# A change to a kernel

A Trainium2 kernel in Tile for eight cores. Each change is traced through the code before it is run; then its result is given, and at the end why.

## The inputs

From the reference program:

~~~python
D_MODEL = 1024
BATCH = 1
SEQ = 1024
DEPTH = 1
HEAD_DIM = 64
N_HEADS_NA = 8
N_HEADS_DIL = 8
N_HEADS = N_HEADS_NA + N_HEADS_DIL
D_NA = N_HEADS_NA * HEAD_DIM
D_DIL = N_HEADS_DIL * HEAD_DIM
D_MIX = D_NA + D_DIL
D_FF = 2816
GRID_W = 64
NA_KH = 8
NA_KW = 16
NA_COL_BLOCK = 16
NA_COL_SPAN = 32
DIL_PATTERNS = ((128, 1), (512, 4), (2048, 16))
DIL_QBLOCK = 128
T5_BUCKETS = 32
T5_MAX_DIST = 1024
NORM_EPS = 1e-6
MASK_VALUE = -1e30
kernel_name = 'hybrid_na_dilated_macaron_layer'
_drawn_inputs = setup_float32
def setup_float32(seed: int = 0) -> dict:
    key = jax.random.key(0)
    ks = jax.random.split(key, 20)
    def nrm(k, shape, scale):
        return jax.random.normal(k, shape, jnp.float32) * scale
    def gain(k, shape):
        return 1.0 + 0.05 * jax.random.normal(k, shape, jnp.float32)
    return {
        'x': nrm(ks[0], (BATCH, SEQ, D_MODEL), 1.0),
        'ffn1_pre_g': gain(ks[1], (DEPTH, D_MODEL)),
        'ffn1_w_gate': nrm(ks[2], (DEPTH, D_MODEL, D_FF), D_MODEL ** -0.5),
        'ffn1_w_up': nrm(ks[3], (DEPTH, D_MODEL, D_FF), D_MODEL ** -0.5),
        'ffn1_w_down': nrm(ks[4], (DEPTH, D_FF, D_MODEL), D_FF ** -0.5),
        'ffn1_post_g': gain(ks[5], (DEPTH, D_MODEL)),
        'mix_pre_g': gain(ks[6], (DEPTH, D_MODEL)),
        'w_qkv': nrm(ks[7], (DEPTH, D_MODEL, 3 * D_MIX), D_MODEL ** -0.5),
        'na_rel_bias': nrm(ks[8], (DEPTH, N_HEADS_NA, 2 * NA_KH - 1, 2 * NA_KW - 1), 0.5),
        't5_rel_bias': nrm(ks[9], (N_HEADS_DIL, T5_BUCKETS), 0.5),
        'na_out_g': gain(ks[10], (DEPTH, D_NA)),
        'dil_out_g': gain(ks[11], (DEPTH, D_DIL)),
        'w_out': nrm(ks[12], (DEPTH, D_MIX, D_MODEL), D_MIX ** -0.5),
        'mix_post_g': gain(ks[13], (DEPTH, D_MODEL)),
        'ffn2_pre_g': gain(ks[14], (DEPTH, D_MODEL)),
        'ffn2_w_gate': nrm(ks[15], (DEPTH, D_MODEL, D_FF), D_MODEL ** -0.5),
        'ffn2_w_up': nrm(ks[16], (DEPTH, D_MODEL, D_FF), D_MODEL ** -0.5),
        'ffn2_w_down': nrm(ks[17], (DEPTH, D_FF, D_MODEL), D_FF ** -0.5),
        'ffn2_post_g': gain(ks[18], (DEPTH, D_MODEL)),
    }
def setup_float32(seed=0):
    import zlib
    import numpy as np
    out = dict(_drawn_inputs(seed))
    spreads = {}
    factors = {'ffn2_post_g': 3.675}
    for name, (base, spread) in spreads.items():
        noise = np.random.default_rng([zlib.crc32(name.encode()), seed]).standard_normal(out[name].shape)
        drawn = base * np.exp(spread * noise) if base else spread * noise
        out[name] = jnp.asarray(drawn.astype(out[name].dtype))
    for name, factor in factors.items():
        out[name] = (out[name] * factor).astype(out[name].dtype)
    return out
def setup_inputs():
    return {k: jnp.asarray(v).astype(jnp.bfloat16) for k, v in setup_float32(0).items()}
~~~

## The kernel

This version passes the check below. Parts that the changes do not touch are left out, as marked.

~~~python
import math
import numpy as np
import ml_dtypes
import concourse.bass as bass
from concourse import mybir
from concourse.libnrt import PhysicalAddress, get_dma_mask_from_physical, logical_to_physical_core_id
BF = mybir.dt.bfloat16
F32 = mybir.dt.float32
ALU = mybir.AluOpType
AF = mybir.ActivationFunctionType
AX = mybir.AxisListType
GRP = [list(range(8))]
NF = 11
EPS = 1e-6
NEG = -1e30
WCH = [2, 3, 3, 3]
WD2 = [4, 4, 3]
WD2T = ["wq00", "wq01", "wq02"]
ALL3 = ("core_a", "core_b", "hbm")
K0 = (0, 8, 24, 32)
DELTA = (0, -8, -8, -16)
ZLEN = 1088
def input_shard_spec():
    return {
        "ffn1_w_gate": (None, None, "hbm"),
        "ffn1_w_up": (None, None, "hbm"),
        "ffn1_w_down": (None, "hbm", None),
        "ffn2_w_gate": (None, None, "hbm"),
        "ffn2_w_up": (None, None, "hbm"),
        "ffn2_w_down": (None, "hbm", None),
        "na_rel_bias": (None, ALL3, None, None),
        "t5_rel_bias": (ALL3, None),
    }
def _bucket(rel):
    n = abs(rel)
    if n < 8:
        b = n
    else:
        b = min(8 + int(np.float32(np.log(np.float32(n) / np.float32(8))) / np.float32(math.log(128)) * np.float32(8)), 15)
    return (16 if rel > 0 else 0) + b
def _bf(a):
    return np.ascontiguousarray(a).astype(ml_dtypes.bfloat16)
def _consts():
    c = {}
    c["ident"] = np.eye(128, dtype=np.float32)
    oh = np.zeros((33, ZLEN), np.float32)
    for u in range(383):
        off = u - 191
        oh[_bucket(off) if abs(off) <= 64 else 32, u] = 1
    for u in range(191):
        off = u - 95
        oh[_bucket(off * 4) if abs(off) <= 64 else 32, 383 + u] = 1
    for u in range(511):
        d = u - 255
        oh[_bucket(d * 4) if d % 4 == 0 else 32, 574 + u] = 1
    oh[32, 1085:] = 1
    c["oh"] = oh
    mk = np.zeros((128, 34), np.float32)
    for p in range(128):
        cb, i, cc = p // 32, p // 16 % 2, p % 16
        st = min(max(16 * cb + cc - 8, 0), 48)
        kc = K0[cb] + np.arange(32)
        mk[127 - p, :32][(kc < st) | (kc >= st + 16)] = NEG
        mk[127 - p, 32 if i else 33] = NEG
    c = {k: _bf(v) for k, v in c.items()}
    c["maskf"] = mk
    return c
SYNC = mybir.DependencyInfo(mybir.DependencyClass.Sync, mybir.DependencyReason.DATA)
G_F1PRE, G_MIXPRE, G_OUT, G_F2PRE, G_F1POST, G_MIXPOST = 0, 8, 16, 24, 32, 40
def kernel(tc, ins, outs):
    nc = tc.nc
    with tc.sbuf_pool(name="sb", bufs=1) as pool, \
            tc.tile_pool(name="dram", bufs=1, space=bass.MemoryType.DRAM) as dpool, \
            tc.psum_pool(name="ps", bufs=1, reuse_waits="tile") as psum:
        with tc.manual_schedule():
            Kernel(tc, nc, pool, dpool, psum, ins, outs).run()
class Post:
    def __init__(self, k, ps, rcv, xb, gp, gn, mul, xob, h):
        self.k, self.ps, self.rcv, self.xb, self.gp, self.gn, self.mul, self.xob, self.h = \
            k, ps, rcv, xb, gp, gn, mul, xob, h
    def gain(self, c):
        return self.k.gcolb[:, c:c + 8].unsqueeze(2).broadcast_to([128, 8, 64])
    def row(self, r):
        return r[:].unsqueeze(1).broadcast_to([128, 8, 64])
    def tile(self, name):
        return self.k.sb([128, 8, 64], BF, name, bufs=2)
    def square(self, ap):
        self.sq = self.tile("psq")
        self.k.nc.scalar.activation(self.sq[:], ap, AF.Square)
    def s1(self):
        self.s1a()
        self.s1b()
    def s1a(self):
        nc = self.k.nc
        y = self.ps
        if self.rcv is not None:
            yt = self.tile("py")
            nc.vector.tensor_tensor(yt[:], self.ps, self.rcv, op=ALU.add)
            y = yt[:]
        self.square(y)
        self.y = y
    def s1b(self):
        self.yg = self.tile("pyg")
        self.k.nc.vector.tensor_tensor(self.yg[:], self.y, self.gain(self.gp), op=ALU.mult)
    def mm(self, ps):
        k, nc = self.k, self.k.nc
        for c in range(8):
            nc.tensor.matmul(ps, lhsT=k.C["ones"][:], rhs=self.sq[:, c, :], start=(c == 0), stop=(c == 7),
                             skip_group_check=True)
        self.s = ps
    def pow(self, mul):
        k, nc = self.k, self.k.nc
        v = k.sb([128, 64], F32, "pv", bufs=2)
        nc.scalar.activation(v[:], self.s, AF.Ln, scale=mul / 1024, bias=k.eps[:, 0:1] if mul == 1.0 else k.eps[:, 1:2])
        r = k.sb([128, 64], BF, "prr", bufs=2)
        nc.scalar.activation(r[:], v[:], AF.Exp, scale=-0.5)
        return r
    def s2(self):
        self.s2a()
        self.s2b()
    def s2a(self):
        self.r2 = self.pow(1.0 / self.mul)
    def s2b(self):
        nc, r = self.k.nc, self.r2
        self.t = self.tile("pt")
        nc.vector.tensor_tensor(self.t[:], self.yg[:], self.row(r), op=ALU.mult)
        nc.vector.tensor_tensor(self.xob, self.t[:], self.xb, op=ALU.add)
        self.square(self.xob)
        self.xg = self.tile("pxg")
        nc.vector.tensor_tensor(self.xg[:], self.xob, self.gain(self.gn), op=ALU.mult)
    def s3(self):
        r = self.pow(1.0)
        self.k.nc.vector.tensor_tensor(self.h, self.xg[:], self.row(r), op=ALU.mult)
class Kernel:
    def __init__(self, tc, nc, pool, dpool, psum, ins, outs):
        self.tc, self.nc, self.pool, self.dpool, self.psum = tc, nc, pool, dpool, psum
        self.ins, self.outs = ins, outs
        self.chain, self.skews = [], []
        self.turn, self.turn2, self.nrot = 0, 0, 4
    def sb(self, shape, dt, name, bufs=1, tag=None):
        return self.pool.tile(shape, dt, name=name, tag=tag or name, bufs=bufs)
    def bk(self, bank, shape, dt, name):
        return self.psum.tile(shape, dt, name=name, offset=2048 * bank, bufs=1)
    def b1(self, shape, dt, name):
        self.turn += 1
        return self.bk(self.turn % self.nrot, shape, dt, name)
    def b2(self, shape, dt, name):
        self.turn2 += 1
        return self.bk(4 + 2 * (self.turn2 % 2), shape, dt, name)
    def fill(self, n, bank, cols=512):
        t = self.bk(bank, [128, 512], F32, "fill")
        for _ in range(n):
            self.mm(t[:, 0:cols], self.zero[:], self.zero[:].unsqueeze(1).broadcast_to([128, cols // 128, 128]), True)
    def mm(self, out, lhsT, rhs, start=False, stop=True):
        self.nc.tensor.matmul(out, lhsT=lhsT, rhs=rhs, start=start, stop=stop, skip_group_check=True)
    def load(self, out, in_, depth=3, after=None):
        h = self.nc.sync.dma_start(out=out, in_=in_)
        if len(self.chain) >= depth:
            self.tc.add_manual_dep(h.ins, self.chain[-depth].ins.name, SYNC, reason="load depth")
        if after is not None:
            self.tc.add_manual_dep(h.ins, after.ins.name, SYNC, reason="load behind a send")
        self.chain.append(h)
    def run(self):
        self.setup()
        self.load_ffn1()
        self.load_mix()
        self.pre1()
        self.ffn1()
        self.attention()
        self.outproj()
        self.ffn2()
    def const(self, k, eng, tag=None, bufs=1):
        v = self.consts[k]
        d = self.nc.inline_tensor(v, "const_" + k)
        t = self.sb(list(v.shape), F32 if k[-1] == "f" else BF, "c_" + k, tag=tag, bufs=bufs)
        eng.dma_start(out=t[:], in_=d[:, :])
        self.C[k] = t
    def setup(self):
        nc, ins = self.nc, self.ins
# ... lines 180 to 192 left out
        nc.vector.memset(self.zero[:], 0.0)
        self.fill(12, 7)
        self.mhalf = self.sb([128, 64], F32, "mhalf")
        nc.gpsimd.memset(self.mhalf[:], -0.5)
# ... lines 197 to 199 left out
    def setup_late(self):
        nc, ins = self.nc, self.ins
# ... lines 202 to 204 left out
        g.dma_start(out=t5[0:32, :], in_=ins["t5_rel_bias"][0].rearrange("(a b) -> a b", b=1))
        self.const("oh", g, tag="oT")
        rrow = self.sb([1, 512], BF, "rrow")
        g.memset(rrow[:], 0.0)
# ... lines 209 to 212 left out
        at = 0
# ... lines 214 to 217 left out
    def perms(self):
        nc, I = self.nc, self.C["ident"]
        for n, dt in (("ones", BF), ("pna", BF), ("pdil", BF), ("flip", BF), ("flipd", BF), ("pairf", F32)):
            self.C[n] = self.sb([128, 128], dt, "c_" + n)
        C = self.C
        cp = nc.vector.tensor_copy
# ... lines 224 to 232 left out
    def wtile(self, i, key, j, k):
        return self.sb([128, 8, k * 128], BF, "w%s%d_%d" % (key, i, j), tag="w%s%d" % (key, j))
    def load_gu(self, i, chunks, after=None, depth=3):
        W = self.W.setdefault(i, {"g": [], "u": [], "d": []})
        for j in chunks:
            k, at = WCH[j], sum(WCH[:j])
            for key, n in (("g", "gate"), ("u", "up")):
                t = self.wtile(i, key, j, k)
                src = self.ins["ffn%d_w_%s" % (i, n)][0, :, at * 128:(at + k) * 128]
                self.load(t[:], src.rearrange("(c p) f -> p c f", p=128), after=after, depth=depth)
                after = None
                W[key].append(t)
    def load_d(self, i, chunks, tags, js, after=None, depth=3):
        for j in js:
            k, at = chunks[j], sum(chunks[:j])
            t = self.sb([128, k, 1024], BF, "wd%d_%d" % (i, j), tag=tags[j])
            self.load(t[:], self.ins["ffn%d_w_down" % i][0, at * 128:(at + k) * 128, :].rearrange("(c p) f -> p c f", p=128),
                      after=after, depth=depth)
            after = None
            self.W[i]["d"].append(t)
    def load_ffn1(self):
        self.W = {}
        self.load_gu(1, range(4))
        self.load_d(1, WCH, ["wd%d" % j for j in range(4)], range(4))
    def load_mix(self):
        self.wqkv = []
        src = self.ins["w_qkv"][0].rearrange("(c p) f -> p c f", p=128)
        for t in range(3):
            w = self.sb([128, 8, 512], BF, "wq0%d" % t)
            for h in range(4):
                c = slice(2 * h, 2 * h + 2)
                self.load(w[:, c, :], src[:, c, bass.ds((self.pid & 1) * 512 + t * 1024, 512)], depth=4)
            self.wqkv.append(w)
    def load_out(self, after):
        self.wout = self.sb([128, 8, 1024], BF, "wout")
        src = self.ins["w_out"][0].rearrange("(c p) f -> p c f", p=128)
        for c in range(8):
            self.load(self.wout[:, c], src[:, c], depth=2, after=after)
            after = None
    def rstd(self, ss, n, mul, w=1):
        nc = self.nc
        v = self.sb([128, w], F32, "v%d" % w, bufs=2)
        nc.vector.tensor_scalar(v[:], ss, mul / n, mul * EPS, op0=ALU.mult, op1=ALU.add)
        r = self.sb([128, w], F32, "r%d" % w, bufs=2)
        nc.gpsimd.tensor_tensor(r[:], v[:], self.mhalf[:, 0:w], op=ALU.pow)
        return r
    def gains(self, rows, at):
        n = rows.shape[0]
        gp = self.b1([128, n], BF, "gp")
        self.nc.tensor.transpose(gp[:], rows[:], self.C["ident"][0:n, 0:n])
        if at == G_F1PRE:
            self.nc.vector.tensor_copy(self.gcol[:, at:at + n], gp[:])
        else:
            self.nc.vector.tensor_copy(self.gcolb[:, at:at + n], gp[:])
    def pre1(self):
# ... lines 288 to 290 left out
        ss = self.sb([128, 2], F32, "ss1")
        junk = [self.sb([128, 1024], BF, "junk%d" % t, tag=("oT", "on")[t]) for t in range(2)]
        nc.scalar.activation(junk[0][:], self.x2b[:, 0, :], AF.Square, accum_out=ss[:, 0:1])
        nc.vector.scalar_tensor_tensor(junk[1][:], self.x2b[:, 1, :], 1.0, self.x2b[:, 1, :], op0=ALU.mult, op1=ALU.mult,
                                       accum_out=ss[:, 1:2])
        diag = []
        for t in range(2):
# ... lines 298 to 302 left out
            if t == 0:
                self.gains(self.rows1, G_F1PRE)
        self.fill(3, 7)
        self.setup_late()
        for t in range(2):
            dst = self.xn[:, :, 2 * t:2 * t + 2]
            for h in range(2):
                ps = self.b1([128, 4, 128], F32, "tps")
                for c in range(4):
                    at = (4 * h + c) * 128
                    self.mm(ps[:, c, :], self.x2b[:, t, at:at + 128], diag[t][:], c == 0)
                pv = ps[:].rearrange("p c (b k) -> p c b k", b=2)
                if h == 0:
                    nc.vector.tensor_tensor(dst[:, 0:4], pv, g[:, 0:4].unsqueeze(2).unsqueeze(3).broadcast_to([128, 4, 2, 64]),
                                            op=ALU.mult)
                else:
                    for c in range(4):
                        nc.scalar.activation(dst[:, 4 + c], pv[:, c], AF.Copy, scale=g[:, 4 + c:5 + c])
            self.fill(1 - t, 7)
        nc.scalar.preload_act_table(AF.Silu)
    def residual(self):
        nc = self.nc
        self.gains(self.rows, G_MIXPRE)
        ps = self.b2([128, 8, 128], BF, "xps")
        for c in range(8):
            nc.tensor.transpose(ps[:, c, :], self.x2b[:, 0, c * 128:(c + 1) * 128], self.C["ident"][:])
        nc.vector.tensor_copy(self.xT[:].rearrange("p b c k -> p c b k"), ps[:].rearrange("p c (b k) -> p c b k", b=2))
    def pair_send(self, cc, dst, src, sem):
        for arm in self.tc.SwitchCoreId([mybir.EngineType.Pool], n=128):
            pd = logical_to_physical_core_id(arm.logical ^ 1, arm.node_id_4, trn_type="TRN2")
            pa = PhysicalAddress.from_phys(pd)
            m = get_dma_mask_from_physical(int(arm) % 128, pd)
            h = cc.remote_dma(dst, src, remote_sem=sem, pid=pa.pnc, routing_id=pa.rid, dma_engine_mask=m)
        cc.wait_inc(sem, bin(m).count("1"), acquire=[dst])
        return h
    def a2a(self, cc, pairs, sem):
        inc = 0
        for d, s in pairs:
            inc += cc.remote_dma_broadcast_einops(d, s, remote_sem=sem, rearrange="R p S f -> S p R f")
        cc.wait_inc(sem, inc, acquire=[d for d, _ in pairs])
        return cc.last_trigger
    def pair_block(self, outs, n=2):
        return self.tc.collective(replica_groups=GRP, shared_outs=outs, sems=n, alternate_barrier_sems=True)
    def act_mul(self, ps, hT, f):
        nc = self.nc
        sg = self.sb([128, 256], F32, "sg", bufs=2)
        nc.scalar.activation(sg[:], ps[:, 0, :], AF.Silu)
        nc.vector.tensor_tensor(hT[:, f, :], ps[:, 1, :], sg[:], op=ALU.mult)
    def gu_mm(self, ps, W, f, rhs, cols, first):
        j, k = [(j, k) for j, n in enumerate(WCH) for k in range(n)][f]
        for t, key in enumerate("gu"):
            for c in range(8):
                self.mm(ps[:, t, cols], W[key][j][:, c, k * 128:(k + 1) * 128], rhs(c),
                        first and t == 0 and c == 0, c == 7)
    def gate_up(self, i, xn, hooks={}, hT=None, f0=0):
        if hT is None:
            hT = self.sb([128, NF, 256], BF, "hT")
        for f in range(f0, NF):
            if f in hooks:
                hooks[f]()
            ps = self.b1([128, 2, 256], F32, "gu")
            self.gu_mm(ps, self.W[i], f, (lambda c: xn[:, c]) if i == 1 else (lambda c: xn[:, :, c, :]), slice(0, 256), True)
            self.act_mul(ps, hT, f)
        return hT
    def down_T(self, ps, hT, col, hooks={}):
        for f in range(NF):
            j, k = [(j, k) for j, n in enumerate(WCH) for k in range(n)][f]
            w = self.W[1]["d"][j]
            if f in hooks:
                hooks[f]()
            for c in range(8):
                self.mm(ps[:, c, :], w[:, k, c * 128:(c + 1) * 128], hT[:, f, col:col + 64],
                        f == 0 and c == 0, f == NF - 1)
    def down_L(self, ps, hT, col):
        for f in range(NF):
            j, k = [(j, k) for j, n in enumerate(WD2) for k in range(n)][f]
            w = self.W[2]["d"][j]
            for h in range(2):
                self.mm(ps[64 * h:64 * h + 64, :], hT[:, f, col:col + 64], w[:, k, h * 512:(h + 1) * 512],
                        f == 0, f == NF - 1)
    def evac2(self, dst, src):
        self.nc.vector.tensor_copy(dst[:, 0:256], src[:, 0:256])
        self.nc.scalar.copy(dst[:, 256:512], src[:, 256:512])
    def ffn1(self):
# ... lines 387 to 391 left out
        P = [Post(self, None, rcv[:, a].rearrange("p (c k) -> p c k", c=8), self.xT[:, a],
                  G_F1POST, G_MIXPRE, 0.25, self.x1b[:, a], h[:, a]) for a in range(2)]
        def part(a, hooks={}):
            ps = self.bk(4 + 2 * a, [128, 8, 64], F32, "D%d" % a)
            self.down_T(ps, hT, 128 + 64 * a, hooks)
            self.evac2(snd[:, a], ps[:].rearrange("p c k -> p (c k)"))
            self.pair_send(cc, rcv[:, a], snd[:, a], cc.sems[a])
        def own(a, hooks={}):
            ps = self.bk(5 + 2 * a, [128, 8, 64], F32, "E%d" % a)
            P[a].ps = ps[:]
            self.down_T(ps, hT, 64 * a, hooks)
        def mid1():
            P[0].mm(sps[:, 0])
            P[0].s2()
        def mid2():
            P[0].mm(sps[:, 1])
            P[0].s3()
            self.load_out(self.pair_send(cc, h[:, 2], h[:, 0], cc.sems[2]))
        with self.pair_block([rcv[:, 0], rcv[:, 1], h[:, 2]], 3) as cc:
            hT = self.gate_up(1, self.xn, {1: self.bias_z, 2: self.bias_store, 3: self.perms, 4: self.residual, **{f: self.bias_skew for f in range(5, 10)}})
            self.nc.scalar.preload_act_table_set("natural_log_exp_and_others")
            part(0)
            own(0)
            sps = self.bk(4, [128, 2, 64], F32, "sps")
            P[0].s1()
            part(1, {8: mid1})
            own(1, {6: mid2})
        sps2 = self.bk(5, [128, 2, 64], F32, "sps2")
        self.qkv(h, P[1], sps2)
    def bias_z(self):
        nc, C, t5 = self.nc, self.C, self.t5
        zps = self.b2([1, 1024], F32, "zps")
        zps2 = self.b2([1, 64], F32, "zps2")
        for a in (0, 512):
            nc.tensor.matmul(zps[:, a:a + 512], lhsT=t5[:], rhs=C["oh"][:, a:a + 512], start=True, stop=True)
        nc.tensor.matmul(zps2[:], lhsT=t5[:], rhs=C["oh"][:, 1024:], start=True, stop=True)
        self.zrow = self.sb([1, ZLEN], BF, "zrow", tag="on")
        nc.vector.tensor_copy(self.zrow[:, 0:1024], zps[:])
        nc.vector.tensor_copy(self.zrow[:, 1024:], zps2[:])
    def bias_store(self):
        zd = self.dpool.tile([1, ZLEN], BF, name="zd")
        self.nc.gpsimd.dma_start(out=zd[:], in_=self.zrow[:])
        rd = self.dpool.tile([1, 512], BF, name="rd")
        self.nc.gpsimd.dma_start(out=rd[:], in_=self.rrow[:])
        self.zt, self.rt = zd[:].tensor, rd[:].tensor
# ... lines 437 to 452 left out
        for _ in range(3):
# ... lines 454 to 471 left out
    def qkv(self, h, P1, sps):
        nc = self.nc
        low = slice(0, 64)
        snd = [self.sb([128, 8, 256], BF, "snd%d" % t, tag=("xn", "hT", "sndv")[t]) for t in range(3)]
        r1 = self.sb([128, 3, 1024], BF, "qk1", tag="wd1")
# ... lines 477 to 490 left out
        ps = {}
        def mms(t, a, cols, rhs, first, hook=None):
            if first:
                ps[t] = [self.b1([128, 2, 128], F32, "qkvps") for _ in range(2)]
            for j in range(4):
                if j == 2 and hook:
                    hook()
                for c in range(8):
                    self.mm(ps[t][j // 2][:, j % 2, cols], self.wqkv[t][:, c, j * 128:(j + 1) * 128], rhs(c),
                            first and j % 2 == 0 and c == 0, c == 7)
        def evac(t, a):
            sc = 0.125 if t == 0 else 1.0
            for js in range(2):
                for par in range(2):
                    src = ps[t][js][64 * par:64 * par + 64].rearrange("p j (b k) -> p j b k", b=2)
                    dst = snd[t][low, 4 * js:4 * js + 4].rearrange("p (j e) (b a k) -> p e a j b k", e=2, b=2, a=2)[:, par, a]
                    if js == 0:
                        nc.vector.tensor_scalar(dst, src, sc, None, op0=ALU.mult)
                    else:
                        nc.scalar.activation(dst, src, AF.Copy, scale=sc)
        def both(t, hook=None):
            mms(t, 0, slice(0, 128), lambda c: h[:, 0::2, c, :], True, hook)
        def mid1():
            P1.mm(sps[:, 0])
            P1.s2()
        def mid2():
            P1.mm(sps[:, 1])
            P1.s3()
        with self.tc.collective(replica_groups=GRP, shared_outs=[h[:, 3]] + rcv, sems=4) as cc:
            P1.s1()
            mms(0, 0, slice(0, 64), lambda c: h[:, 0, c, :], True)
            mms(0, 0, slice(64, 128), lambda c: h[:, 2, c, :], False, mid1)
            evac(0, 0)
            both(1)
            mid2()
            self.pair_send(cc, h[:, 3], h[:, 1], cc.sems[3])
            self.bias_sum()
            evac(1, 0)
            both(2)
            evac(2, 0)
            for ts in ((0, 1), (2,)):
                for t in ts:
                    mms(t, 1, slice(0, 64), lambda c: h[:, 1, c, :], True)
                for t in ts:
                    mms(t, 1, slice(64, 128), lambda c: h[:, 3, c, :], False)
                    evac(t, 1)
                    self.after_qkv = self.a2a(cc, [(rcv[t], snd[t][low])], cc.sems[t])
        nc.gpsimd.memset(self.kz[1][64:128], 0.0)
        self.rcv = rcv
    def arrange_na(self):
        nc = self.nc
        q, k = self.rcv[0][:, 0::2, :], self.rcv[1][:, 0::2, :]
        low = slice(0, 64)
        kd = self.kz[0][low].rearrange("p (r b) k -> p r (b k)", b=2)
        src = q.rearrange("p r (b i cb cc) -> p r b i cb cc", b=2, i=2, cb=4)
        dst = self.qz[0][low].rearrange("p (r b) (cb i cc) -> p r b i cb cc", b=2, cb=4, i=2)
        for b in range(2):
            nc.vector.tensor_copy(dst[:, 0, b], src[:, 0, b])
        for r in range(0, 4, 2):
            nc.vector.tensor_copy(kd[:, r:r + 2], k[:, r:r + 2])
        def rest():
            for b in range(2):
                for i in range(2):
                    nc.vector.tensor_copy(dst[:, 1:4, b, i], src[:, 1:4, b, i])
        return rest
    def arrange_dil(self):
        g = self.nc.gpsimd
        low = slice(0, 64)
        self.kc = self.sb([128, 4, 256], BF, "kc", tag="sndv")
        g.memset(self.kc[64:128], 0.0)
# ... lines 561 to 568 left out
    def v_na_layout(self):
# ... lines 570 to 573 left out
        for h in range(2):
            ps = self.b1([128, 4, 4, 64], BF, "vps")
            for b in range(4):
                for cb in range(4):
# ... lines 578 to 582 left out
            if h == 0:
                nc.vector.tensor_copy(self.v_na[:, 0:4], ps[:])
            else:
                nc.scalar.copy(self.v_na[:, 4:7], ps[:, 0:3])
                nc.scalar.copy(self.v_na[0:64, 7], ps[0:64, 3])
    def v_dil_layout(self):
# ... lines 589 to 592 left out
        vg = self.vd.rearrange("p a k -> p (a k)").rearrange("p (y g) -> p y g", g=4)
        ps = self.b1([128, 8, 64], BF, "vps")
        for t in range(8):
            nc.tensor.transpose(ps[:, t, :], self.vd[:, t, :], hi)
# ... lines 597 to 600 left out
        nc.gpsimd.tensor_copy(self.v_mix[64:128, 1:8, :], self.v_c[64:128, 0:7, :])
        ps = self.b1([128, 8, 64], BF, "vps")
        for b in range(2):
            for g in range(4):
                nc.tensor.transpose(ps[:, 4 * b + g, :], vg[:, b * 128:(b + 1) * 128, g], hi)
        nc.scalar.copy(self.v_cls, ps[:])
    def softmax(self, S, P, L, n):
        nc = self.nc
        nm = self.sb([128, 1], F32, "nm", bufs=4)
        den = self.sb([128, 1], F32, "den", bufs=4)
        nc.vector.reduce_max(nm[:], S, axis=AX.X, negate=True)
        nc.scalar.activation(P, S, AF.Exp, bias=nm[:], accum_out=den[:])
        return den
    def inverse(self, den):
        rd = self.sb([128, 1], F32, "rd", bufs=4)
        self.nc.vector.reciprocal(rd[:], den[:])
        return rd
    def na_scores(self, T):
        nc, C = self.nc, self.C
        q = self.qz[0][:, T, :]
        kr = self.kz[0].rearrange("p a (i c) -> p (a i) c", i=2)
        s = min(max(2 * T - 4, 0), 8)
        n = 9 if 2 <= T <= 5 else 8
        N = self.b2([128, 512], F32, "N")
        a = s - 2 * T + 6
        bias = self.nti[:] if n == 9 else self.nte[:, a:a + 8, :]
        for cb in range(4):
            self.mm(N[32 * cb:32 * cb + 32, 0:n * 32], q[:, 32 * cb:32 * cb + 32], kr[:, s:s + n, K0[cb]:K0[cb] + 32], True)
        yield
        self.mm(N[:, 0:n * 32], C["flip"][:], bias.rearrange("p a b -> p (a b)"))
        yield
        P = self.PN[T % 3]
        rd = self.softmax(N[:, 0:n * 32], P[:, 0:n * 32], n * 32, 0)
        self.ahead.append((P, rd, n, s))
    def na_flip(self, T, P, rd, n, s):
        nc = self.nc
        nb = 3 if n == 9 else 2
        PT = self.b1([128, 3, 128], BF, "PT")
        for i in range(nb):
            nc.tensor.transpose(PT[:, i, :], P[:, i * 128:(i + 1) * 128], self.C["ident"][:])
        PS = self.sb([128, 3, 128], BF, "PSn", bufs=2)
        nc.vector.tensor_copy(PS[:, 0:nb], PT[:, 0:nb])
        return T, PS, self.inverse(rd), nb, s
    def na_values(self, T, PS, rd, nb, s):
        nc = self.nc
        O = self.b1([128, 64], F32, "O")
        for j in range(nb):
            for cb in range(4):
                self.mm(O[32 * cb:32 * cb + 32, :], PS[:, j, 32 * cb:32 * cb + 32], self.v_na[:, (s + 4 * j) // 2, cb, :], j == 0)
        yield
        nc.scalar.activation(self.osnd[:, 0, T, :], O[:], AF.Copy, scale=rd[:])
    def dil_scores(self, T):
        nc, C = self.nc, self.C
        q = self.qz[1][:, T, :]
        kT = self.kz[1].rearrange("p a b -> p (a b)")
        kg = self.kc
        S = self.b2([128, 1024], F32, "S")
        y0, y1 = max(0, 32 * T - 64), min(256, 32 * T + 96)
        L = y1 - y0
        yp = y0 - (32 * T - 64)
        for g in range(4):
            self.mm(S[32 * g:32 * g + 32, 256:512], q[:, 32 * g:32 * g + 32], kg[:, g, :], True)
        for g in range(4):
            self.mm(S[32 * g:32 * g + 32, 512:512 + L], q[:, 32 * g:32 * g + 32], kg[:, g, y0:y1], True)
        yield
        self.mm(S[:, 0:256], C["flipd"][:], self.bt1[:, 1 if T == 0 else 2 if T == 7 else 0, :])
        self.mm(S[:, 256:512], C["flip"][:], self.bt3[:, 224 - 32 * T:480 - 32 * T])
        self.mm(S[:, 512:512 + L], C["flip"][:], self.bt2[:, yp:yp + L])
        if T < 7:
            self.mm(S[:, 0:64], q, kT[:, 128 * T + 128:128 * T + 192])
        if T > 0:
            self.mm(S[:, 64:128], q, kT[:, 128 * T - 64:128 * T])
        self.mm(S[:, 128:256], q, kT[:, 128 * T:128 * T + 128])
        yield
        P = self.sb([128, 672], BF, "P", bufs=3)
# ... lines 676 to 678 left out
    def dil_flip(self, T, P, rd):
        nc = self.nc
        PT = self.b1([128, 4, 128], BF, "PT")
        for i, a in enumerate((128, 0, 256, 384)):
            nc.tensor.transpose(PT[:, i, :], P[:, a:a + 128], self.C["ident"][:])
        PS = self.sb([128, 4, 128], BF, "PSd", bufs=2)
        nc.vector.tensor_copy(PS[:], PT[:])
        return T, PS, self.inverse(rd)
    def dil_values(self, T, PS, rd):
        nc = self.nc
        O = self.b1([128, 64], F32, "O")
        for b in range(2):
            for g in range(4):
                self.mm(O[32 * g:32 * g + 32, :], PS[:, 2 + b, 32 * g:32 * g + 32], self.v_cls[:, 4 * b + g, :], b == 0)
        yield
        self.mm(O[:], PS[:, 0, :], self.v_c[:, T, :])
        self.mm(O[:], PS[:, 1, :], self.v_mix[:, T, :])
        nc.scalar.activation(self.osnd[:, 1, T, :], O[:], AF.Copy, scale=rd[:])
    def attention(self):
        nc = self.nc
        self.om = self.sb([128, 2, 8, 64], BF, "om")
        items = [(n, T) for n in range(2) for T in range(8)]
        score, flip, value = (self.na_scores, self.dil_scores), (self.na_flip, self.dil_flip), (self.na_values, self.dil_values)
        self.nrot = 3
        rest = self.arrange_na()
        self.fill(4, 7)
        self.ahead = []
        for T in range(2):
            list(score[0](T))
        self.fill(2, 7)
        rest()
        self.load_gu(2, range(3), after=self.after_qkv)
        self.load_gu(2, [3], depth=2)
        self.load_d(2, WD2, WD2T, [0], depth=2)
        self.gL = self.sb([128, 512], BF, "gL")
        for h in range(2):
            nc.sync.dma_start(out=self.gL[64 * h:64 * h + 64, :],
                              in_=self.ins["ffn2_post_g"][0:1, h * 512:(h + 1) * 512].partition_broadcast(64))
        with self.tc.collective(replica_groups=GRP, shared_outs=[self.om[:, 0], self.om[:, 1]], sems=2) as cc:
            done = []
            for i in range(16):
                work = []
                if i < 14:
                    m, U = items[i + 2]
                    work.append(score[m](U))
                for _ in range(2 if i == 14 else i >= 2 and i < 15):
                    m, args = done.pop(0)
                    work.append(value[m](*args))
                for g in work + work[:i < 14]:
                    next(g, None)
                for g in work[::-1] if i < 14 else work:
                    list(g)
                if i == 9:
                    self.nrot = 4
                n, T = items[i]
                done.append((n, flip[n](T, *self.ahead.pop(0))))
                if i == 0:
                    self.v_na_layout()
                if i == 1:
                    self.arrange_dil()
                if i == 5:
                    self.v_dil_layout()
                if i == 9:
                    self.a2a(cc, [(self.om[:, 0], self.osnd[:, 0])], cc.sems[0])
                if i == 11:
                    self.out_square(0)
                if i == 12:
                    self.out_rstd()
                if i == 13:
                    self.out_scale(0)
                if i < 9:
                    self.fill(1, 3, 256)
                if i == 14:
                    self.out_flip(0)
                    self.fill(1, 7, 256)
            self.oT = self.sb([128, 8, 128], BF, "oT")
            self.out_gain(0)
            for m, args in done:
                list(value[m](*args))
            self.a2a(cc, [(self.om[:, 1], self.osnd[:, 1])], cc.sems[1])
    def out_square(self, n):
        junk = self.sb([128, 512], BF, "psq", bufs=2)
        self.ov = self.sb([128, 3], F32, "v1", bufs=2)
        self.nc.scalar.activation(junk[:], self.om[:, n].rearrange("p r e -> p (r e)"), AF.Square, accum_out=self.ov[:, 0:1])
    def out_rstd(self):
        v = self.ov
        self.nc.scalar.activation(v[:, 1:2], v[:, 0:1], AF.Ln, scale=1.0 / 512, bias=self.eps[:, 0:1])
        self.nc.scalar.activation(v[:, 2:3], v[:, 1:2], AF.Exp, scale=-0.5)
    def out_scale(self, n):
        self.on = self.sb([128, 512], BF, "on%d" % n, tag="on")
        self.nc.vector.tensor_scalar(self.on[:], self.om[:, n].rearrange("p r e -> p (r e)"), self.ov[:, 2:3], None,
                                     op0=ALU.mult)
    def out_flip(self, n):
        ps = self.flips = [self.b1([128, 2, 128], BF, "tps") for _ in range(2)]
        for c in range(4):
            self.nc.tensor.transpose(ps[c // 2][:, c % 2, :], self.on[:, c * 128:(c + 1) * 128],
                                     self.C[("pna", "pdil")[n]][:])
    def out_gain(self, n):
        for h in range(2):
            a, c = G_OUT + 4 * n + 2 * h, 4 * n + 2 * h
            self.nc.vector.tensor_tensor(self.oT[:, c:c + 2, :], self.flips[h][:],
                                         self.gcolb[:, a:a + 2].unsqueeze(2).broadcast_to([128, 2, 128]), op=ALU.mult)
    def outproj(self):
        ps = [self.bk(4 + a, [128, 8, 64], F32, "mixps%d" % a) for a in range(2)]
        sps = [self.bk(6, [128, 4, 64], F32, "sps%d" % a) for a in range(1)][0]
        self.nrot = 4
        def proj(a, cs):
            for c in cs:
                for o in range(8):
                    self.mm(ps[a][:, o, :], self.wout[:, c, o * 128:(o + 1) * 128], self.oT[:, c, 64 * a:64 * a + 64],
                            c == 0 and o == 0, c == 7)
        proj(0, range(4))
        self.out_square(1)
        self.out_rstd()
        self.out_scale(1)
        proj(1, range(3))
        self.out_flip(1)
        self.out_gain(1)
        proj(1, range(3, 4))
        self.fill(1, 7)
        x2b = self.x2 = self.sb([128, 2, 8, 64], BF, "x2b_", tag="h1")
        xn = self.xn = self.sb([128, 4, 8, 64], BF, "xn2", tag="xn")
        P = [Post(self, ps[a][:], None, self.x1b[:, a], G_MIXPOST, G_F2PRE, 1.0, x2b[:, a], xn[:, a]) for a in range(2)]
        hT = self.hT2 = self.sb([128, NF, 256], BF, "hT2", tag="hT")
        self.NS = NS = 4
        with self.pair_block([xn[:, 2], xn[:, 3]]) as cc:
            proj(0, range(4, 8))
            P[0].s1()
            proj(1, range(4, 6))
            P[0].mm(sps[:, 0])
            proj(1, range(6, 8))
            P[0].s2a()
            P[1].s1a()
            P[0].s2b()
            P[1].s1b()
            P[1].mm(sps[:, 1])
            self.fill(2, 7)
            P[0].mm(sps[:, 2])
            self.fill(3, 7)
            P[0].s3()
            h = self.pair_send(cc, xn[:, 2], xn[:, 0], cc.sems[0])
            P[1].s2a()
            P[1].s2b()
            gu = [self.b1([128, 2, 128], F32, "gu") for _ in range(NS)]
            for f in range(NS):
                self.gu_mm(gu[f], self.W[2], f, lambda c: xn[:, 0, c, :], slice(0, 64), True)
                if f == 2:
                    P[1].mm(sps[:, 3])
            P[1].s3()
            self.nc.scalar.preload_act_table(AF.Silu)
            self.pair_send(cc, xn[:, 3], xn[:, 1], cc.sems[1])
            self.load_d(2, WD2, WD2T, [1, 2], after=h)
            self.tail_consts()
            for f in range(NS):
                self.gu_mm(gu[f], self.W[2], f, lambda c: xn[:, 2, c, :], slice(64, 128), False)
                self.act_half(gu[f], 0, f)
    def act_half(self, ps, a, f):
        nc = self.nc
        sg = self.sb([128, 128], F32, "sg", bufs=2)
        nc.scalar.activation(sg[:], ps[:, 0, :], AF.Silu)
        nc.vector.tensor_tensor(self.hT2[:, f, 128 * a:128 * a + 128], ps[:, 1, :], sg[:], op=ALU.mult)
    def gate_up_half(self, a, f0, hooks):
        for f in range(f0, NF):
            if f in hooks:
                hooks[f]()
            ps = self.b1([128, 2, 128], F32, "gu")
            self.gu_mm(ps, self.W[2], f, lambda c: self.xn[:, a::2, c, :], slice(0, 128), True)
            self.act_half(ps, a, f)
    def x2_natural(self, a):
        ps = self.bk(4 + a, [128, 512], BF, "x2ps")
        tr = self.nc.tensor.transpose
        I = self.C["ident"][:]
        if a == 0:
            for j in range(4):
                for h in range(2):
                    tr(ps[64 * h:64 * h + 64, j * 128:(j + 1) * 128], self.x2[:, 0, 4 * h + j, :], I)
        else:
            for g in range(2):
                for j in range(2):
                    at = 256 * g + 128 * j
                    for q in range(4):
                        tr(ps[32 * q:32 * q + 32, at:at + 128], self.x2[:, 1, 2 * q + j, 32 * g:32 * g + 32], I)
        self.nc.vector.tensor_copy(self.x2L[:, a], ps[:])
    def tail_consts(self):
        nc = self.nc
        q = self.C["quadf"] = self.sb([128, 128], F32, "c_quadf", tag="bt1")
        p = self.C["pairf"]
        nc.gpsimd.tensor_tensor(q[:, 0:32], p[:, 0:32], p[:, 32:64], op=ALU.add)
        for h in range(1, 4):
            nc.gpsimd.tensor_copy(q[:, 32 * h:32 * h + 32], q[:, 0:32])
        self.gQ = self.sb([128, 256], BF, "gQ", tag="bt23")
        for h in range(4):
            nc.sync.dma_start(out=self.gQ[32 * h:32 * h + 32, :],
                              in_=self.ins["ffn2_post_g"][0:1, h * 256:(h + 1) * 256].partition_broadcast(32))
    def down_Q(self, ps, hT, col, fs):
        for f in fs:
            j, k = [(j, k) for j, n in enumerate(WD2) for k in range(n)][f]
            w = self.W[2]["d"][j]
            for q in range(4):
                self.mm(ps[32 * q:32 * q + 32], hT[:, f, col:col + 32], w[:, k, q * 256:(q + 1) * 256], f == 0, f == NF - 1)
    def to_rank0(self, cc, every, sem):
        for arm in self.tc.SwitchCoreId([mybir.EngineType.Pool], n=128):
            r, base = arm.logical % 8, arm.logical - arm.logical % 8
            phys = lambda k: logical_to_physical_core_id(base + k, arm.node_id_4, trn_type="TRN2")
            pd = phys(0)
            if r:
                pa = PhysicalAddress.from_phys(pd)
                m = get_dma_mask_from_physical(int(arm) % 128, pd)
                cc.remote_dma(every[:, r], every[:, 0], remote_sem=sem, pid=pa.pnc, routing_id=pa.rid, dma_engine_mask=m)
            else:
                n = sum(bin(get_dma_mask_from_physical(phys(k), pd)).count("1") for k in range(1, 8))
                cc.wait_inc(sem, n, acquire=[every[:, 1:8]])
    def ffn2(self):
        nc, tc = self.nc, self.tc
        hT = self.hT2
        shape = [[128, 8, 512], [128, 8, 256], [128, 8, 256]]
        every = [self.sb(shape[a], BF, "every%d" % a, tag="ev%d" % a) for a in range(3)]
        snd = self.sb([128, 2, 512], BF, "ysnd2", tag="ysnd")
        rcv = self.sb([128, 2, 512], BF, "yrcv2", tag="yrcv")
        self.x2L = self.sb([128, 2, 512], BF, "x2L", tag="x2b")
        st = [{}, {}, {}]
        W = [512, 256, 256]
        D = [None] * 3
        C = self.C
        def at(t, a):
            return t[:, 1, 256 * (a - 1):256 * a] if a else t[:, 0]
        def recv(a):
            self.mm(D[a][:], C["ident"][:], at(rcv, a))
        def s1(a):
            junk = self.sb([128, 512], BF, "psq", bufs=2)
            ss = st[a]["ss"] = self.sb([128, 1], F32, "ss", bufs=2)
            nc.scalar.activation(junk[:, 0:W[a]], D[a][:], AF.Square, accum_out=ss[:])
            yg = st[a]["yg"] = self.sb([128, 512], BF, "pyg", bufs=2)
            nc.vector.tensor_tensor(yg[:, 0:W[a]], D[a][:], (self.gQ if a else self.gL)[:], op=ALU.mult)
        def s2(a):
            ps = (self.bk(6, [128, 1], F32, "pp0") if a == 0 else self.b1([128, 1], F32, "pp"))
            self.mm(ps[:], C["quadf" if a else "pairf"][:], st[a]["ss"][:], True)
            if a == 0:
                r = self.rstd(ps[:], 1024, 4.0)[:]
            else:
                v = self.sb([128, 2], F32, "v1", bufs=2)
                nc.scalar.activation(v[:, 0:1], ps[:], AF.Ln, scale=4.0 / 1024, bias=self.eps[:, 1:2])
                nc.scalar.activation(v[:, 1:2], v[:, 0:1], AF.Exp, scale=-0.5)
                r = v[:, 1:2]
            nc.vector.scalar_tensor_tensor(every[a][:, 0], st[a]["yg"][:, 0:W[a]], r, at(self.x2L, a),
                                           op0=ALU.mult, op1=ALU.add)
            self.to_rank0(cc, every[a], cc.sems[3 + a])
        def out(a):
            h, k = 1024 // W[a], 64 if a == 0 else 32
            for j in range(h):
                dst = self.outs[0][0].rearrange("(r b k) (h f) -> b h k r f", r=8, k=k, h=h)[0 if a == 0 else a + 1, j]
                nc.sync.dma_start(out=dst, in_=every[a][k * j:k * j + k])
        def send(a, ps):
            w = W[a] // 2
            src = at(snd, a)
            nc.vector.tensor_copy(src[:, 0:w], ps[:, 0:w])
            nc.scalar.copy(src[:, w:], ps[:, w:])
            self.pair_send(cc, at(rcv, a), src, cc.sems[a])
        def first():
            recv(0)
            s1(0)
        shared = [at(rcv, a) for a in range(3)] + [e[:, 1:8] for e in every]
        self.gate_up_half(0, self.NS, {7: lambda: self.x2_natural(0)})
        with tc.collective(replica_groups=GRP, shared_outs=shared, sems=6) as cc:
            Z = self.bk(6, [128, 512], F32, "Z0")
            self.down_L(Z, hT, 64)
            send(0, Z)
            D[0] = self.bk(7, [128, 512], F32, "Y0")
            self.down_L(D[0], hT, 0)
            self.gate_up_half(1, 0, {1: first, 3: lambda: s2(0), 6: lambda: self.x2_natural(1)})
            nc.scalar.preload_act_table_set("natural_log_exp_and_others")
            self.nrot = 2
            Z = [self.bk(b, [128, 256], F32, "Z%d" % b) for b in (4, 5)]
            D[1:] = [self.bk(b, [128, 256], F32, "Y%d" % b) for b in (2, 3)]
            self.down_Q(Z[0], hT, 192, range(NF))
            send(1, Z[0])
            self.down_Q(Z[1], hT, 224, range(NF))
            send(2, Z[1])
            self.down_Q(D[1], hT, 128, range(NF))
            recv(1)
            s1(1)
            self.down_Q(D[2], hT, 160, range(8))
# ... lines 961 to 964 left out
            s2(2)
        with tc.If(self.pid == 0):
            for a in range(3):
                out(a)
~~~

## The check

Each version is built for the chip and then run in the instruction-level simulator with its race detector on. The run must end, and the outputs must be finite and agree with the reference within bounds. A version can fail by a data race, a semaphore race, a deadlock, NaN or inf, wrong values, a read of memory that it has not written, or a refusal by the build. The simulator fills memory that was never written with NaN and refuses most reads of bytes that still belong to an earlier tile. Tile gives a tile its slot at its first write; tiles of one tag take their slots in the order in which the code first writes them, while other ready work may be reordered; a deadlock over slots is found when the kernel is built.

## Change 1, to the kernel above

~~~diff
--- before.py
+++ after.py
@@ -136,7 +136,7 @@
         self.tc, self.nc, self.pool, self.dpool, self.psum = tc, nc, pool, dpool, psum
         self.ins, self.outs = ins, outs
         self.chain, self.skews = [], []
-        self.turn, self.turn2, self.nrot = 0, 0, 4
+        self.turn, self.turn2, self.turn3, self.nrot = 0, 0, -1, 4
     def sb(self, shape, dt, name, bufs=1, tag=None):
         return self.pool.tile(shape, dt, name=name, tag=tag or name, bufs=bufs)
     def bk(self, bank, shape, dt, name):
@@ -147,6 +147,9 @@
     def b2(self, shape, dt, name):
         self.turn2 += 1
         return self.bk(4 + 2 * (self.turn2 % 2), shape, dt, name)
+    def b3(self, shape, dt, name):
+        self.turn3 += 1
+        return self.bk(2 + 2 * (self.turn3 % 3), shape, dt, name)
     def fill(self, n, bank, cols=512):
         t = self.bk(bank, [128, 512], F32, "fill")
         for _ in range(n):
@@ -621,7 +624,7 @@
         kr = self.kz[0].rearrange("p a (i c) -> p (a i) c", i=2)
         s = min(max(2 * T - 4, 0), 8)
         n = 9 if 2 <= T <= 5 else 8
-        N = self.b2([128, 512], F32, "N")
+        N = self.b3([128, 512], F32, "N")
         a = s - 2 * T + 6
         bias = self.nti[:] if n == 9 else self.nte[:, a:a + 8, :]
         for cb in range(4):
@@ -654,7 +657,7 @@
         q = self.qz[1][:, T, :]
         kT = self.kz[1].rearrange("p a b -> p (a b)")
         kg = self.kc
-        S = self.b2([128, 1024], F32, "S")
+        S = self.b3([128, 1024], F32, "S")
         y0, y1 = max(0, 32 * T - 64), min(256, 32 * T + 96)
         L = y1 - y0
         yp = y0 - (32 * T - 64)
@@ -699,7 +702,7 @@
         self.om = self.sb([128, 2, 8, 64], BF, "om")
         items = [(n, T) for n in range(2) for T in range(8)]
         score, flip, value = (self.na_scores, self.dil_scores), (self.na_flip, self.dil_flip), (self.na_values, self.dil_values)
-        self.nrot = 3
+        self.nrot = 2
         rest = self.arrange_na()
         self.fill(4, 7)
         self.ahead = []
@@ -728,8 +731,6 @@
                     next(g, None)
                 for g in work[::-1] if i < 14 else work:
                     list(g)
-                if i == 9:
-                    self.nrot = 4
                 n, T = items[i]
                 done.append((n, flip[n](T, *self.ahead.pop(0))))
                 if i == 0:
@@ -746,11 +747,11 @@
                     self.out_rstd()
                 if i == 13:
                     self.out_scale(0)
-                if i < 9:
-                    self.fill(1, 3, 256)
+                if i < 6:
+                    self.fill(1, 7, 256)
                 if i == 14:
                     self.out_flip(0)
-                    self.fill(1, 7, 256)
+                    self.fill(1, 5, 256)
             self.oT = self.sb([128, 8, 128], BF, "oT")
             self.out_gain(0)
             for m, args in done:
@@ -769,14 +770,18 @@
         self.nc.vector.tensor_scalar(self.on[:], self.om[:, n].rearrange("p r e -> p (r e)"), self.ov[:, 2:3], None,
                                      op0=ALU.mult)
     def out_flip(self, n):
-        ps = self.flips = [self.b1([128, 2, 128], BF, "tps") for _ in range(2)]
+        if n == 0:
+            t = self.bk(4, [128, 4, 128], BF, "tps")
+            ps = self.flips = [t[:, 0:2], t[:, 2:4]]
+        else:
+            ps = self.flips = [self.b1([128, 2, 128], BF, "tps")[:] for _ in range(2)]
         for c in range(4):
             self.nc.tensor.transpose(ps[c // 2][:, c % 2, :], self.on[:, c * 128:(c + 1) * 128],
                                      self.C[("pna", "pdil")[n]][:])
     def out_gain(self, n):
         for h in range(2):
             a, c = G_OUT + 4 * n + 2 * h, 4 * n + 2 * h
-            self.nc.vector.tensor_tensor(self.oT[:, c:c + 2, :], self.flips[h][:],
+            self.nc.vector.tensor_tensor(self.oT[:, c:c + 2, :], self.flips[h],
                                          self.gcolb[:, a:a + 2].unsqueeze(2).broadcast_to([128, 2, 128]), op=ALU.mult)
     def outproj(self):
         ps = [self.bk(4 + a, [128, 8, 64], F32, "mixps%d" % a) for a in range(2)]
@@ -876,7 +881,8 @@
             w = self.W[2]["d"][j]
             for q in range(4):
                 self.mm(ps[32 * q:32 * q + 32], hT[:, f, col:col + 32], w[:, k, q * 256:(q + 1) * 256], f == 0, f == NF - 1)
-    def to_rank0(self, cc, every, sem):
+    def to_rank0(self, cc, every, sem, parts=slice(0, 128)):
+        every = every[parts]
         for arm in self.tc.SwitchCoreId([mybir.EngineType.Pool], n=128):
             r, base = arm.logical % 8, arm.logical - arm.logical % 8
             phys = lambda k: logical_to_physical_core_id(base + k, arm.node_id_4, trn_type="TRN2")
@@ -922,7 +928,11 @@
                 r = v[:, 1:2]
             nc.vector.scalar_tensor_tensor(every[a][:, 0], st[a]["yg"][:, 0:W[a]], r, at(self.x2L, a),
                                            op0=ALU.mult, op1=ALU.add)
-            self.to_rank0(cc, every[a], cc.sems[3 + a])
+            if a < 2:
+                self.to_rank0(cc, every[a], cc.sems[3 + a])
+            else:
+                for h in range(2):
+                    self.to_rank0(cc, every[a], cc.sems[5 + h], slice(64 * h, 64 * h + 64))
         def out(a):
             h, k = 1024 // W[a], 64 if a == 0 else 32
             for j in range(h):
@@ -939,7 +949,7 @@
             s1(0)
         shared = [at(rcv, a) for a in range(3)] + [e[:, 1:8] for e in every]
         self.gate_up_half(0, self.NS, {7: lambda: self.x2_natural(0)})
-        with tc.collective(replica_groups=GRP, shared_outs=shared, sems=6) as cc:
+        with tc.collective(replica_groups=GRP, shared_outs=shared, sems=7) as cc:
             Z = self.bk(6, [128, 512], F32, "Z0")
             self.down_L(Z, hT, 64)
             send(0, Z)
~~~

### Trace

1. The hunks in order.
- `__init__`: adds `turn3 = -1`.
- `b3`: new rotation over banks 2, 4, 6, each start `2 + 2 * (turn3 % 3)`.
- `na_scores`: `N` [128,512] F32 (one bank) moves from `b2` to `b3`.
- `dil_scores`: `S` [128,1024] F32 (two banks) moves to `b3`, so pairs 2-3, 4-5, 6-7.
- `attention`: `nrot` 3 becomes 2; the reset to 4 at i == 9 goes; fills move from bank 3 (i < 9) to bank 7 (i < 6); the fill at i == 14 moves from bank 7 to bank 5.
- `out_flip(0)`: one tile in bank 4, [128,4,128] BF; `out_flip(1)`: `b1` tiles sliced with `[:]`.
- `out_gain`: drops `[:]` on `self.flips[h]`.
- `to_rank0`: new `parts`, and `every = every[parts]`.
- `s2`: group 2 is sent as two halves on `sems[5]` and `sems[6]`.
- `ffn2`: `sems=6` becomes 7.

2. Do the score banks collide with the `b1` banks? With `nrot = 2`, `b1` uses `turn % 2`, banks 0 and 1. `b3` uses 2 to 7. Tiles are made through `psum.tile(..., offset=2048*bank)` in one pool, so a later tile on the same bytes waits on the earlier tile's accessors. The two sets are disjoint inside the loop.

3. How many score tiles live together? Prologue: T=0 gets turn3=0, bank 2; T=1 gets turn3=1, bank 4. At i=0, item 2 gets bank 6; i=1, item 3 gets bank 2, whose item 0 was read by softmax in the prologue. Middle trip i=6: item 8, the first `S`, turn3=8, start 6, banks 6-7. i=13: item 15, turn3=15, 15 % 3 = 0, banks 2-3. Item 14 is banks 6-7, item 13 banks 4-5. Each previous user has had its exp issued in an earlier trip, before the new first write, so no wait points forward.

4. Do the fills land on an accumulating bank? `fill(1, 7, 256)` runs for i < 6, that is i = 0 to 5. Item 8's `S`, written at i=6, is the first score tile to reach bank 7. While i <= 5, scores are `N` tiles of one bank: 2, 4 or 6. So bank 7 is free then. Fill matmuls all use `start=True` on their own tile. At i=6, `S` over 6-7 waits for the fill by tile reuse, and TensorE keeps issue order. Closed.

5. Does each bank of `S` still get a start before accumulation? The bytes 256:512 lie in the first bank, 512:512+L in the second. `True` starts are given per quadrant g in each bank: `S[32g:32g+32, 256:512]` and `S[32g:.., 512:512+L]`. Columns 0:256 are then written without start; their bits are clear after the quadrant's start, so they overwrite. Bank base parity does not enter, and no other tile is interleaved in the pair. The Trainium skill's PSUM page gives exactly this zero region of one bank per quadrant. The move preserves it.

6. Is the value/flip traffic on two `b1` banks deadlock-prone? In a trip i=5: `value` generator makes `O`, then flip makes `PT`. The order for i < 14 is `work + work[:1]` advanced: score (first part), then values up to the first yield, for up to two values at i >= 2.
For `2 if i == 14 else i >= 2 and i < 15`: i=14 pops two, other trips one. At i=14 work is two values, no score. `next(g)` runs each: na/dil `O` matmuls on bank A, then bank B, both open. Then `list(g)` in order: the first finishes and is evacuated, the second finishes. Then `flip` for item 14 makes `PT` on bank A again, waiting for the first `O`'s evacuation, already issued. No forward wait.
For ordinary trips: one `O`, then `PT`, alternating. At i=0 `v_na_layout` adds two `vps`, i=5 `v_dil_layout` makes two visible `b1` tiles; each is evacuated before its bank recurs two allocations later, as far as printed: the first `vps` copy sits in omitted lines 597-600, which stay unjudged.

7. Was the old `nrot = 4` at i == 9 needed later? `out_flip(0)` previously took two `b1` banks; it now takes bank 4. After the loop `args` in `done`: appended 16, popped i=2..13 gives 12, plus two at 14 gives 14; two remain at the end. Each remaining value uses one `b1` tile in turn, and `list` completes it. `outproj` sets `nrot = 4` itself before any other `b1`. Closed.

8. Is bank 4 free at i == 14 for `out_flip(0)`? Item 13 sat on 4-5 (turn3=13, 13 % 3 = 1); its softmax was issued at trip 11. Item 14 is 14 % 3 = 2, banks 6-7; item 15 is banks 2-3. So bank 4's last reader is long issued. The tile is 4*128*2 = 1024 bytes, within the bank. Then `fill(1, 5, 256)` uses bank 5, freed by the same item 13. Then `mixps0` at bank 4 and `mixps1` at bank 5 in `outproj` wait for `out_gain(0)`'s reads and the fill, both issued earlier. `out_gain(0)` comes after the loop, reading bank 4 with VectorE; nothing else writes bank 4 between.

9. Is the transposed output legal? `ps[c // 2][:, c % 2, :]` on `t[:, 0:2]` gives [128,128] BF from an SBUF `on` slice and a BF identity-like permutation; runs are 128 elements, even and 4-byte aligned (c*256 bytes). A 2-byte transpose overwrites its words, so the four in one bank do not disturb each other. `self.flips[h]` is an AP of [128,2,128] in both branches; VectorE takes it as its only PSUM input.

10. `bk(6)` as `sps` in `outproj`, with item 14 on 6-7: its exp is issued in trip 12. `fill(1, 7)` in `outproj` likewise. `b1` there can reach banks 2 and 3, held by item 15 whose softmax was issued in trip 13. Closed.

11. The tail: does splitting `every[2]` keep semaphores sound? `every[parts]` for the default is `every[0:128]`; for a=2, `every[2][0:64]` and `[64:128]`, an AP of [64,8,256]. Inside, `every[:, r]` and `every[:, 0]` index that AP. Each half uses `sems[5]` and `sems[6]`, both below 7; `sems[3]`, `sems[4]` for a = 0, 1; `sems[0..2]` for pair sends. So all seven are distinct and each has one increment set.
Each half's wait: `n` sums mask bits for seven senders; each sender issues one `remote_dma` with the same mask per half, so the increment per semaphore equals `n`, as in the unsplit case. The mask depends on cores, not on shape. `pair_send` counts `bin(m).count("1")` for transfers of any shape, and the send count is by the given mask.

12. Does a 64-partition transfer occupy every masked engine so the count is met? The mask is an argument to `remote_dma`, and waits are written from mask bits; the Trainium skill does not say how a remote copy splits over a mask. A 64-partition send is likely treated as one of 128 partitions would be.

13. Does rank 0 acquire all bytes before reading? `acquire=[every[:, 1:8]]` on half 0 and half 1 together cover partitions 0:128 of slots 1 to 7. `shared_outs` still names `e[:, 1:8]` of the full tile. `out(2)` reads `every[2][32*j : 32*j+32]` for j = 0..3, j=0,1 in the first half and j=2,3 in the second; each read falls under one acquire. Slot 0 is rank 0's own, written by `scalar_tensor_tensor` over all 128 partitions before either send.

14. Do the two sends read before the write? Both follow the VectorE write in code and depend on `every[2][:, 0]`. Lines 961-964 are left out, between `down_Q(D[2])` and `s2(2)`, and not judged; `s2(2)` is the printed caller.

15. Weighing: no printed line gives a collision, forward wait, unset bytes or miscount. The riskiest new accesses are the two-bank `S` at 2-3 against `b1`, closed by `self.nrot = 2`, and the split send, closed by distinct `sems[5 + h]` with its own `n`. The remaining doubt is the extra semaphore and the switch arms at build, plus two `b1` banks around the omitted `v_dil_layout` lines. The forecast is a pass.

Verdict before the run: it passes the check (chance of passing: 77 in 100).

### Result

The version passed the check.

## Why change 1 passed

A near version deadlocked:

~~~text
concourse.bass_interp.DeadlockException: Deadlock detected!
Tile PT_2667 (needed by I-2668, InstMatmult from kernel.py::686) is waiting for a slot of tag 'offset=2048 bytes=2048 bufs=1 align_bytes=32' of pool 'ps' (bufs=1); all of that tag's slots are held by tps_2659.
If the tiles on a line above must be live at the same time, raise bufs= for their tag or give some of them another tag.
If tiles on the same bytes must be live at the same time, give one of them other bytes, for example with offset= or a larger ring window.
Core 0, ins I-2669, InstMatmult from kernel.py::686 deadlocked waiting for instruction I-2668, InstMatmult from kernel.py::686 to start in instruction I-2669
[cut]
~~~

From that version to this one:

~~~diff
--- before.py
+++ after.py
@@ -771,5 +771,9 @@
                                      op0=ALU.mult)
     def out_flip(self, n):
-        ps = self.flips = [self.b1([128, 2, 128], BF, "tps") for _ in range(2)]
+        if n == 0:
+            t = self.bk(4, [128, 4, 128], BF, "tps")
+            ps = self.flips = [t[:, 0:2], t[:, 2:4]]
+        else:
+            ps = self.flips = [self.b1([128, 2, 128], BF, "tps")[:] for _ in range(2)]
         for c in range(4):
             self.nc.tensor.transpose(ps[c // 2][:, c % 2, :], self.on[:, c * 128:(c + 1) * 128],
@@ -778,5 +782,5 @@
         for h in range(2):
             a, c = G_OUT + 4 * n + 2 * h, 4 * n + 2 * h
-            self.nc.vector.tensor_tensor(self.oT[:, c:c + 2, :], self.flips[h][:],
+            self.nc.vector.tensor_tensor(self.oT[:, c:c + 2, :], self.flips[h],
                                          self.gcolb[:, a:a + 2].unsqueeze(2).broadcast_to([128, 2, 128]), op=ALU.mult)
     def outproj(self):
~~~

The riskiest point is `out_flip(0)` at `i == 14`. Its output is read only by `out_gain(0)`, which is issued after the loop. In between, trip 15 calls `flip`, so `dil_flip` takes a new `PT` from `b1`.

Before the change, `nrot` was 4 from `i == 9`: the two `tps` tiles took two banks and `PT` a third. With `self.nrot = 2` and the reset removed, `b1` has banks 0 and 1 only.

The near version kept two `b1` tiles in `out_flip(0)`. They fill both banks, so the next `PT` needs the bank of the first `tps`. The message says so: `PT_2667` waits for `offset=2048`, bank 1, held by `tps_2659`. The release is the `out_gain(0)` read on VectorE. It is issued after the `tensor_copy` of that `PT`, which needs the `PT` first. The message gives no trip, but counted from the diff's line numbers `kernel.py::686` is the transpose in `dil_flip`, and the only `dil_flip` call after `out_flip(0)` is trip 15's.

`t = self.bk(4, [128, 4, 128], BF, "tps")` moves the long-lived flips out of `b1`. By `b3`, bank 4 last held item 13 (13 % 3 = 1), whose scores were finished in trip 11. Nothing takes bank 4 before `out_gain(0)`; `mixps0` comes later.

The deciding rule, that a tile keeps its slot until its last reader has run, shows in the message and the code's bank choices.

On a chip. No chip run of this version is shown, and a pass in the simulator leaves that open.

The trace in hindsight. The forecast was right. Steps 7 and 8 decided it: the flips leave `b1`, and bank 4 is free until `out_gain(0)`. Neither names the actual danger, the `PT` made in trip 15 while the flips are still live; step 6 runs trip 14 and omits trip 15. No step that the verdict rests on is false, but two have slips. Step 5 calls the columns 256:512 and 512:512+L of `S` bytes. Step 6 speaks of up to two values in trips before 14 and of one in every trip other than 14; the code pops one in trips 2 to 13 and none in trips 0, 1 and 15. The recounts hold: two values remain after the loop, 13 % 3 = 1, and the flip tile is 1024 bytes.

Step 12 rested on a guess about how a 64-partition send uses its mask. Steps 6 and 14 set aside left-out lines, and step 8 relied on the partly printed dilated softmax. The result settles the doubts about seven semaphores, the split send and the two `b1` banks for the check only.

To carry over. When a change shrinks a rotating set of PSUM banks, list every tile whose reader is issued later than the next allocation, and check that the bank which the rotation gives to each allocation in between is not held by one of them.
